# A change to a kernel

A Trainium2 kernel in raw Bass. Each change is traced through the code before it is run; then its result is given, and at the end why.

## The inputs

From the reference program:

~~~python
D_MODEL = 2048
BATCH = 1
SEQ = 256
DEPTH = 1
DEC_BATCH = 8
DEC_SEQ = 1
PAST_LEN = 256
PAGE_SIZE = 128
N_META = 16
SB_HEADS = 16
SB_HEAD_DIM = 64
D_ATTN = SB_HEADS * SB_HEAD_DIM
SB_SCALE = SB_HEAD_DIM ** -0.5
SB_BIAS_INIT = -7.0
Q_BLOCK = 128
D_CONV = D_MODEL // 2
CONV_WIDTH = 31
PEER_HEADS = 8
PEER_N_KEYS = 128
PEER_N_EXPERTS = PEER_N_KEYS * PEER_N_KEYS
PEER_QUERY_DIM = 256
PEER_HALF = PEER_QUERY_DIM // 2
PEER_TOPK = 16
PEER_TOKEN_CHUNK = 128
IN_COLS = 3 * D_ATTN + 2 * D_CONV + 2 * D_MODEL
SPLITS = (D_ATTN, 2 * D_ATTN, 3 * D_ATTN, 3 * D_ATTN + 2 * D_CONV, 3 * D_ATTN + 2 * D_CONV + D_MODEL)
RMS_EPS = 1e-6
LN_EPS = 1e-5
kernel_name = "hybrid_stickbreak_conformer_peer_step"
_drawn_inputs = setup_inputs
def setup_inputs(seed: int = 0) -> dict:
    key = jax.random.key(seed)
    ks = jax.random.split(key, 24)
    n_pages = PAST_LEN // PAGE_SIZE
    n_used = DEC_BATCH * n_pages
    n_pool = n_used + (n_used + 3) // 4
    f32 = jnp.float32
    def nrm(k, shape, scale):
        return jax.random.normal(k, shape, f32) * scale
    page_table = jax.random.permutation(ks[0], n_pool)[:n_used].reshape(DEC_BATCH, n_pages).astype(jnp.int32)
    return {
        'x_prompt': nrm(ks[1], (BATCH, SEQ, D_MODEL), 1.0),
        'x_sample': nrm(ks[2], (DEC_BATCH, DEC_SEQ, D_MODEL), 1.0),
        'cache_k': nrm(ks[3], (DEPTH, n_pool, PAGE_SIZE, SB_HEADS, SB_HEAD_DIM), 1.0),
        'cache_v': nrm(ks[4], (DEPTH, n_pool, PAGE_SIZE, SB_HEADS, SB_HEAD_DIM), 1.0),
        'state_conv': nrm(ks[5], (DEPTH, DEC_BATCH, CONV_WIDTH - 1, D_CONV), 0.5),
        'page_table': page_table,
        'meta_tokens': nrm(ks[6], (N_META, D_MODEL), 1.0),
        'norm_mix_g': 1.0 + nrm(ks[7], (DEPTH, D_MODEL), 0.02),
        'w_in': nrm(ks[8], (DEPTH, D_MODEL, IN_COLS), D_MODEL ** -0.5),
        'sb_bias': SB_BIAS_INIT + nrm(ks[22], (DEPTH, SB_HEADS), 0.1),
        'w_dw': nrm(ks[9], (DEPTH, CONV_WIDTH, D_CONV), CONV_WIDTH ** -0.5),
        'b_dw': nrm(ks[10], (DEPTH, D_CONV), 0.02),
        'conv_ln_g': 1.0 + nrm(ks[11], (DEPTH, D_CONV), 0.02),
        'conv_ln_b': nrm(ks[12], (DEPTH, D_CONV), 0.02),
        'w_branch_attn': nrm(ks[13], (DEPTH, D_ATTN, D_MODEL), D_ATTN ** -0.5),
        'w_branch_conv': nrm(ks[14], (DEPTH, D_CONV, D_MODEL), D_CONV ** -0.5),
        'w_out': nrm(ks[15], (DEPTH, D_MODEL, D_MODEL), D_MODEL ** -0.5),
        'norm_ffn_g': 1.0 + nrm(ks[16], (DEPTH, D_MODEL), 0.02),
        'w_query': nrm(ks[17], (DEPTH, D_MODEL, PEER_HEADS * PEER_QUERY_DIM), D_MODEL ** -0.5),
        'sub_keys': nrm(ks[18], (DEPTH, 2, PEER_N_KEYS, PEER_HALF), PEER_HALF ** -0.5),
        'expert_u': nrm(ks[19], (DEPTH, PEER_N_EXPERTS, D_MODEL), D_MODEL ** -0.5),
        'expert_v': nrm(ks[20], (DEPTH, PEER_N_EXPERTS, D_MODEL), 0.5 * PEER_HEADS ** -0.5),
        'norm_final_g': 1.0 + nrm(ks[21], (D_MODEL,), 0.02),
    }
def setup_inputs(seed=0):
    import zlib
    import numpy as np
    out = dict(_drawn_inputs(seed))
    spreads = {}
    factors = {'cache_k': 3.058,
     'cache_v': 2.873,
     'sb_bias': 8.0,
     'b_dw': 3.749,
     'conv_ln_g': 4.952,
     'conv_ln_b': 5.439,
     'w_branch_attn': 2.854,
     'norm_ffn_g': 4.301,
     'norm_final_g': 2.759}
    for name, (base, spread) in spreads.items():
        noise = np.random.default_rng([zlib.crc32(name.encode()), seed]).standard_normal(out[name].shape)
        drawn = base * np.exp(spread * noise) if base else spread * noise
        out[name] = __import__('jax').numpy.asarray(drawn.astype(out[name].dtype))
    for name, factor in factors.items():
        out[name] = (out[name] * factor).astype(out[name].dtype)
    return out
~~~

## The kernel

This version passes the check below. Parts that the changes do not touch are left out, as marked.

~~~python
from contextlib import ExitStack
import concourse.bass as bass
from concourse import mybir
F32 = mybir.dt.float32
F32R = mybir.dt.float32r
U32 = mybir.dt.uint32
I32 = mybir.dt.int32
ACT = mybir.ActivationFunctionType
ALU = mybir.AluOpType
AX_X = mybir.AxisListType.X
P = 128
D = 2048
KD = D // P
SEQ, DEC, META = 256, 8, 16
LIVE = SEQ + DEC
NT = LIVE + META
HEADS, HD = 16, 64
DA = HEADS * HD
KA = DA // P
DC = 1024
KC = DC // P
# ... lines 22 to 32 left out
PAIR_Q, PAIR_V, PAIR_GLU, PAIR_IN = 4, 12, 20, T_IN // 2
# ... lines 34 to 54 left out
def program(nc, ctx, weights, xT, gains, u_tiles, expert_v, v_rows, cache_k, cache_v, stateT, page_table, sb_bias,
# ... lines 56 to 69 left out
    ones = place("ones", at["ident"], [P, P])
    iota = place("iota", at["ones"], [P, P])
# ... lines 72 to 82 left out
    dw = place("dw", at["pen"], [P, KC, TAPS])
    cvec = place("cvec", at["dw"], [P, 3, KC])
# ... lines 85 to 102 left out
    yc = place("yc", at["x"], [P, KC, LIVE])
    attn = place("attn", at["yc"], [P, KA, LIVE])
    qkv = place("qkv", at["attn"], [P, 3 * KA, NT])
# ... lines 106 to 112 left out
    cv = place("cv", at["h_lo"], [P, KC, PADC + META + SEQ])
    st = place("st", at["cv"], [P, KC * DEC * PADC + PADC])
    sg = place("sg", at["st"], [P, NT])
    stp = place("stp", at["sg"], [P, DEC, PADC])
    stn = place("stn", at["stp"], [P, KC, DEC])
# ... lines 118 to 135 left out
    kvbd = place("kvbd", at["sp_hi"], [P, 2 * KA, GH * META])
# ... lines 137 to 155 left out
    QK = at["attn"]
    at_p = [place("at_hi", QK, [P, KA, LIVE], F32R), place("at_lo", QK + 8448, [P, KA, LIVE], F32R)]
    cv_p = [place("cv_hi", QK + 16896, [P, KC, LIVE], F32R), place("cv_lo", QK + 25344, [P, KC, LIVE], F32R)]
# ... lines 159 to 162 left out
    acc2 = place("acc2", at["work2"], [P, LIVE])
    rstd2 = place("rstd2", at["acc2"], [P, LIVE])
# ... lines 165 to 213 left out
    ps = ctx.enter_context(nc.psum_tensor("ps", [P, 8, 512], F32))
# ... lines 215 to 247 left out
    def split_lo(dve, q0, k):
        dve.wait_ge(hi_done, q0 + k + 2 * RAW + 1)
        dve.wait_ge(mm_done, q0 + k + 1)
        nc.vector.tensor_tensor(lo[k % SPLIT][:], raw_quarter(k), hi[k % SPLIT][:].bitcast(F32),
                                ALU.subtract).then_inc(lo_done, 1)
# ... lines 253 to 286 left out
    CALL = (None, 0, KC, KC + KD)
# ... lines 288 to 294 left out
    def pe_sum(pe, total, call, tiles, n):
        pe.wait_ge(sq_used, call + tiles)
        pe.matmul(ps[:, 7, 0:n], ones[:], total[:, 0:n], start=True, stop=True).then_inc(sum_ready, 1)
# ... lines 298 to 319 left out
    def norm_lo_part(dve, parts, slots, s, j, count, n):
        dve.wait_ge(norm_hi, count + 1)
        nc.vector.tensor_tensor(parts[1][:, j, 0:n], slots[:, s, 0:n], parts[0][:, j, 0:n].bitcast(F32),
                                ALU.subtract).then_inc(norm_lo, 1)
# ... lines 324 to 342 left out
    bd_made, bd_ready, at_hi, at_lo = sem("bd_made"), sem("bd_ready"), sem("at_hi"), sem("at_lo")
# ... lines 344 to 350 left out
    NG = HEADS // GH
    NP = DEC * PAGES
    NORM_AT = [1, 2, 3, 4, 5, 7, 8, 9, 10, 11, 13, 14, 15, 16, 17, 18]
    LATER = 3
    def norm_at(step):
        return NORM_AT.index(step) if step in NORM_AT else None
    GATE_TILES = 2 * (PAIR_IN - PAIR_GLU)
    ZERO_N = 2 * NK // GATE_TILES
    PAIR_K = PAIR_Q + 1
    PAIR_SOFT = PAIR_K + DEC
    PAIR_PAGES = PAIR_SOFT + 2
    Z_AFTER = [-1, 7, 15, 23]
    T_AFTER = [4, 12, 20, 28]
    O_AFTER = [6, 14, 22, 30]
    EARLY = 5
    tap_order = []
    for c in range(KC - 1):
        fresh = [(c, 0)] + [(c, k) for k in range(1, EARLY + 1)]
        older = [(c - 1, k) for k in range(EARLY + 1, 2 * EARLY + 1)] if c else []
        both = [fresh.pop(0)]
        while fresh or older:
            both += ([older.pop(0)] if older else []) + ([fresh.pop(0)] if fresh else [])
        tap_order.append(both)
    tap_order.append([(KC - 1, 0)])
    tap_at = {t: n for n, t in enumerate(t for part in tap_order for t in part)}
    rest = []
    for j in range(KC):
        left = [k for k in range(1, TAPS) if (j, k) not in tap_at]
        rest += [((m + 0.5) / len(left), j, k) for m, k in enumerate(left)]
    rest = [(j, k) for _, j, k in sorted(rest)]
# ... lines 381 to 387 stand in the diff
    def slot(i):
        return 2 * (i % 2) + i // 2
    def main_of(t, i):
        return t[:, 256 * slot(i):256 * slot(i) + 256]
    def last_of(t, i):
        return t[:, 1024 + P * slot(i):1024 + P * slot(i) + P]
    def main_bank(i):
        return ps[:, 2 + i % 2, 256 * (i // 2):256 * (i // 2) + 256]
    def last_bank(i):
        return ps[:, 4 + 2 * (i % 2), P * (i // 2):P * (i // 2) + P]
    def taps_of(t):
        ends = [min(TAPS_LEFT, sum(TAPS_IN[:n])) for n in (t, t + 1)]
        return range(*ends)
    with nc.Block() as block:
        @block.sync
        def _(sp):
            def first_quarter(n):
                s, r = n // 2, n % 2
                sp.dma_start(raw[:, s, QT * r:QT * r + QT].rearrange("p a b -> p (a b)"),
                             a_halves[s][:, QT * P * r:QT * P * (r + 1)]).then_inc(raw_in[s][r], 16)
            sp.dma_start(gain[:], gains).then_inc(gain_in, 16)
            for c in range(4):
                sp.dma_start(x[:, QT * c:QT * c + QT], xT[:, QT * c:QT * c + QT]).then_inc(x_in[c], 16)
                first_quarter(c)
            for n in range(4, 2 * RAW):
                first_quarter(n)
            for t, src in ((dw, w_dwT), (cvec, conv_vecs), (bias, sb_bias), (pages, page_table)):
                sp.dma_start(t[:], src).then_inc(vec_in, 16)
            sp.dma_start(st[:, 0:KC * DEC * PADC], stateT.rearrange("p j b t -> p (j b t)")).then_inc(vec_in, 16)
            def stream(first, last):
# ... lines 418 to 423 left out
            sp.dma_start(kvT.rearrange("(j p) t -> p j t", p=P), qkv[:, KA:3 * KA, :]).then_inc(kv_done, 16)
            stream(PAIR_V + 2, PAIR_GLU + 2)
            sp.wait_ge(conv_done, 3 * KC)
# ... lines 427 to 429 left out
            sp.dma_start(conv_s.rearrange("p j b t -> p (j b t)"), st[:, 1:KC * DEC * PADC + 1]).then_inc(kv_done, 16)
# ... lines 431 to 433 left out
        def _(pool):
            pool.sem_inc(tile_free[0], 1)
            pool.sem_inc(tile_free[1], 1)
            nc.gpsimd.memset(ones[:], 1.0).then_inc(fill0, 1)
# ... lines 438 to 445 left out
            for j in range(KC):
                nc.gpsimd.memset(cv[:, j, 0:PADC], 0.0).then_inc(const_ready, 1)
            pool.wait_ge(const_ready, 5 + KC)
# ... lines 449 to 472 left out
            pool.wait_ge(const_ready, 10 + KC)
# ... lines 474 to 503 left out
            for r in range(2):
                for odd in range(2):
                    c = 2 * META * odd + META * r
                    pool.wait_ge(bd_ready, 4 + 2 * r + odd)
                    nc.gpsimd.tensor_copy(
                        kvbd[HD * r:HD * r + HD].rearrange("p (j o) c -> p j o c", o=2)[:, :, odd, c:c + META],
                        qkv[HD * r:HD * r + HD, KA:3 * KA].rearrange("p (j o) t -> p j o t", o=2)[:, :, odd, LIVE:NT])\
# ... lines 511 to 516 left out
            nc.gpsimd.tensor_copy(st[:, PADC:PADC + KC * DEC * PADC].rearrange("p (q t) -> p q t", t=PADC)[:, :, 0],
                                  stn[:].rearrange("p j b -> p (j b)")).then_inc(st_new, 1)
        @block.scalar
        def _(act):
# ... lines 521 to 542 left out
            def hi_one(t, r):
                split_hi(act, 8 * (PAIR_GLU + t // 2), 4 * (t % 2) + AHEAD + r)
# ... lines 545 to 553 left out
            def gate_tile(t):
                for r in range(4):
                    hi_one(t, r)
# ... lines 557 to 592 left out
            for i in range(PAIR_V, PAIR_GLU):
# ... lines 594 to 600 left out
                for r in range(4):
# ... lines 602 to 608 left out
                    if i == PAIR_PAGES and r == 0:
# ... lines 610 to 617 left out
            for g in range(NG):
                t = Z_AFTER[g] + 1
                hi_one(t, 0)
                keep_z(g)
                hi_one(t, 1)
                abs_z(g)
                for r in (2, 3):
                    hi_one(t, r)
                hi_one(t + 1, 0)
                out(t)
                exp_z(g)
                for r in (1, 2, 3):
                    hi_one(t + 1, r)
                hi_one(t + 2, 0)
                out(t + 1)
                ln_z(g)
                for r in (1, 2, 3):
                    hi_one(t + 2, r)
                out(t + 2)
                hi_one(t + 3, 0)
                hi_one(t + 3, 1)
                act.wait_ge(sp_ready, 2 * (g + 1))
                nc.scalar.copy(sp_hi[:], e[:]).then_inc(sp_parts, 1)
                hi_one(t + 3, 2)
                hi_one(t + 3, 3)
                out(t + 3)
                for r in range(4):
                    hi_one(t + 4, r)
                    if r == 1:
                        act.wait_ge(vt_ready, g + 1)
                        nc.scalar.copy(vn[:].rearrange("p a j n -> p (a j n)"), ps[:, 5, :]).then_inc(vn_ready, 1)
                out(t + 4)
                hi_one(t + 5, 0)
                exp_t(g)
                for r in (1, 2, 3):
                    hi_one(t + 5, r)
                out(t + 5)
                if g == NG - 1:
                    act.wait_ge(z_ready, 2 * NG)
                    act.wait_ge(last_ready, 2 * NG)
                    act.wait_ge(zm_ready, NG)
                    act.wait_ge(o_done, 3)
# ... lines 660 to 670 stand in the diff
            pe.sem_inc(o_done, 1)
            pe.sem_inc(mm_done, SPLIT)
            pe.wait_ge(fill0, 3)
            for _ in range(5):
                pe.matmul(ps[:, 6, :].rearrange("p (a b) -> p a b", a=4), ones[:], spread(ones[:], 1, 4),
                          start=True, stop=True)
            pe_tile_follow(pe, 0, 0, h2, LIVE, raw_h_lo, 0)
            pe_tile(pe, 0, 1, h2, LIVE)
            for r in range(4):
                quarter_products(pe, 8, r, ps[:, 2, 0:LIVE], h2, QT * r, LIVE, r == 0, r == 3)
                if r == LATER - 1:
                    pe.wait_ge(x_sum, 3)
                    for j in range(QT):
                        m = pe.matmul(ps[:, 7, 0:NT], ones[:], sqs[:, j, :], start=j == 0, stop=j == QT - 1)
                    m.then_inc(sum_ready, 1)
            pe_tile(pe, 1, 1, h2, LIVE, 3)
            pe_pairs(pe, 2, PAIR_Q, h2, LIVE)
            pe.wait_ge(tile_free[0], PAIR_Q + 1)
            pe_tile_follow(pe, PAIR_Q, 0, h, NT, norm_lo, 0)
            pe.wait_ge(tile_free[1], PAIR_Q + 1)
            pe.wait_ge(const_ready, 10 + KC)
            for j in range(KA):
                m = pe.transpose(ps[0:DEC, 2 + j // 4, P * (j % 4):P * (j % 4) + P], qkv[:, j, SEQ:LIVE], ident[:])
            m.then_inc(q_tr, 1)
            pe_tile(pe, PAIR_Q, 1, h, NT)
            pe_pairs(pe, PAIR_Q + 1, PAIR_V, h, NT)
            def gate_tile(t):
                pe.wait_ge(tile_free[t % 2], PAIR_GLU + t // 2 + 1)
                pe_tile(pe, PAIR_GLU + t // 2, t % 2, h, LIVE)
            def head(g, i):
                r, j = HD * (i % 2), 2 * g + i // 2
                return qkv[r:r + HD, j], qkv[r:r + HD, KA + j]
            def values(g):
                pe.wait_ge(o_done, g + 1)
                for blk in range(2):
                    for j in range(2):
                        m = pe.transpose(ps[:, 5, P * (2 * blk + j):P * (2 * blk + j) + P], qkv[:, 2 * KA + 2 * g + j, P * blk:P * blk + P],
                                         ident[:])
                m.then_inc(vt_ready, 1)
                for j in range(2):
                    pe.transpose(ps[0:GH * META, 7, ZM + P * j:ZM + P * j + P], kvbd[:, KA + 2 * g + j, :],
# ... lines 712 to 760 left out
                              stop=False, skip_group_check=True)
                    for r in range(2):
                        i = 2 * j + r
                        o = ps[HD * r:HD * r + HD, 6, 256 * j:256 * j + 256]
                        pe.matmul(o, vn[:, 0, j, HD * r:HD * r + HD], main_of(e, i), start=False,
                                  stop=False, skip_group_check=True)
                        m = pe.matmul(o[:, P:256], vn[:, 1, j, HD * r:HD * r + HD], last_of(e, i),
                                      start=False, stop=True, skip_group_check=True)
                m.then_inc(o_ready, 1)
            def suffix_decode():
                pe.wait_ge(d_vec, 2)
                pe.matmul(ps[:, 6, 0:256], neg_tri[:], sd[:], start=True, stop=False)
                pe.matmul(ps[:, 6, 0:256].rearrange("p (b g h) -> p b g h", b=DEC, g=PAGES)[:, :, 0, :], neg_ones[:],
                          sd[:, :, 1, :], start=False, stop=True).then_inc(d_pe, 1)
            def page_outputs(q):
                for s in range(4):
                    pe.wait_ge(page_in[s], 16 * (4 + q + 1))
                for half in range(2):
                    for s in range(4):
                        m = pe.matmul(ps[32 * s:32 * s + 32, 2 + 2 * (q // 2) + half, :], epad[:, 4 * q + s, :],
                                      ring[:, s, 512 * half:512 * half + 512], start=q % 2 == 0, stop=q % 2 == 1)
                        if half:
                            m.then_inc(page_used, 1)
            def pick_heads(S):
                pe.wait_ge(vm_ready, S + 1)
                for j in range(KA):
                    m = pe.matmul(ps[:, 6, 8 * j + 4 * S:8 * j + 4 * S + 4], vm[S][:, P * j:P * j + P],
                                  sel[:].rearrange("p c w -> p (c w)"), start=True, stop=True)
                m.then_inc(dec_out, 1)
            for i in range(PAIR_V, PAIR_GLU):
# ... lines 791 to 802 stand in the diff
            pe.wait_ge(bd_ready, 8)
            values(0)
            scores(0)
            for t in range(GATE_TILES):
                gate_tile(t)
                if t in T_AFTER:
                    suffix_sums(T_AFTER.index(t))
                if t in O_AFTER:
                    if t == O_AFTER[0]:
                        pe.wait_ge(d_vec, 3)
                    outputs(O_AFTER.index(t))
                if t in Z_AFTER:
                    values(Z_AFTER.index(t))
                    scores(Z_AFTER.index(t))
        @block.vector
        def _(dve):
            dve.sem_inc(lo_done, 2 * RAW)
            dve.sem_inc(glu_done, 1)
            dve.wait_ge(gain_in, 16)
            for c in range(4):
                dve.wait_ge(x_in[c], 16)
                for j in range(QT * c, QT * c + QT):
                    dve.wait_ge(raw_h_hi, j + 1)
                    nc.vector.scalar_tensor_tensor(out=h2[1][:, j, :], in0=x[:, j, 0:LIVE], scalar=gain[:, 0, j:j + 1],
                                                   in1=h2[0][:, j, :].bitcast(F32), op0=ALU.mult,
                                                   op1=ALU.subtract).then_inc(raw_h_lo, 1)
                if c < AHEAD:
                    split_lo(dve, 0, c)
            def q_out(t):
                tile_done(dve, t // 2, t % 2)
# ... lines 833 to 882 left out
            dve.wait_ge(const_ready, 10 + KC)
# ... lines 884 to 935 left out
            dve.wait_ge(const_ready, 10 + KC)
            for i in range(PAIR_K, PAIR_GLU):
                b = i - PAIR_K
                for k in range(8):
                    split_lo(dve, 8 * i, AHEAD + k)
                    if b < DEC and k % 4 == 3:
                        page_products(b, k // 4)
                    last = 2 * b + k // 4 - 1
                    if 0 <= last < NP and k % 4 == 1:
                        page_sums(last // PAGES, last % PAGES)
                    if i == PAIR_SOFT and k == 2:
                        dve.wait_ge(zd_done, NP)
                        vchain(nc.vector.tensor_tensor(zd[:], zd[:], spread(spread(bias[:], 1, PAGES), 1, DEC),
                                                       ALU.add))
                        vwait(dve)
                        nc.vector.tensor_scalar(sd[:], zd[:], 0.0, None, ALU.max).then_inc(d_vec, 1)
                    if i == PAIR_SOFT + 1 and k == 0:
                        dve.wait_ge(d_act, 3)
                        dve.wait_ge(d_vec, 1)
                        nc.vector.tensor_tensor(sd[:], sd[:], ed[:], ALU.add).then_inc(d_vec, 1)
                    if i == PAIR_SOFT + 1 and k == 4:
                        dve.wait_ge(bd_ready, 4)
                        nc.vector.tensor_copy(neg_tri_r[:], neg_tri[:])
                        nc.vector.tensor_copy(neg_ones_r[:], neg_ones[:])
                        nc.vector.tensor_copy(selb_r[:], selb[:])
                        nc.vector.tensor_copy(tri16_r[:], tri16[:])
                        vchain(nc.vector.tensor_tensor(bm4[:], bias[0:GH * META].rearrange("p (g i) -> p g i", i=GH),
                                                       spread(m16[:], 1, NG), ALU.mult))
                        vwait(dve)
                        vchain(nc.vector.tensor_reduce(bm[:], bm4[:], AX_X, ALU.add))
                    if i == PAIR_PAGES and k == 1:
                        dve.wait_ge(d_pe, 1)
                        nc.vector.tensor_tensor(zd[:].rearrange("p b g h -> p (b g h)"), ps[:, 6, 0:256],
# ... lines 969 to 975 stand in the diff
                            early_tap(j, tp)
                if i >= PAIR_V:
                    glu_out(i - PAIR_V)
            def lo_one(t, r):
                split_lo(dve, 8 * (PAIR_GLU + t // 2), 4 * (t % 2) + AHEAD + r)
            def tap_tile(t):
                taps = taps_of(t)
                for r in range(4):
                    lo_one(t, r)
                    for o in taps[len(taps) * r // 4:len(taps) * (r + 1) // 4]:
                        one_tap(o)
            def state_conv(js):
                for j in js:
                    old = st[:, DEC * PADC * j:DEC * PADC * (j + 1)].rearrange("p (b t) -> p b t", t=PADC)
                    vchain(nc.vector.tensor_tensor(stp[:], old, spread(dw[:, j, 0:PADC], 1, DEC), ALU.mult))
                    vwait(dve)
                    vchain(nc.vector.tensor_reduce(yc[:, j, SEQ:LIVE], stp[:], AX_X, ALU.add))
                    vwait(dve)
            def state_newest():
                dve.sem_inc(st_free, 1)
                for j in range(KC):
                    vchain(nc.vector.scalar_tensor_tensor(out=yc[:, j, SEQ:LIVE], in0=stn[:, j, :],
                                                          scalar=dw[:, j, PADC:TAPS], in1=yc[:, j, SEQ:LIVE],
                                                          op0=ALU.mult, op1=ALU.add))
                vwait(dve)
                vchain(nc.vector.tensor_tensor(yc[:, :, SEQ:LIVE], yc[:, :, SEQ:LIVE], spread(cvec[:, 0, :], 2, DEC),
                                               ALU.add))
            def keep_values(g):
                dve.wait_ge(zm_ready, g + 1)
                nc.vector.tensor_scalar(z[0:GH * META, ZW:], ps[0:GH * META, 7, 0:ZM], bm[:, g:g + 1], None,
# ... lines 1006 to 1018 left out
            def softplus_lo(g, part_of):
                dve.wait_ge(sp_parts, 3 * g + 1)
                cols = ZCOLS[part_of]
                nc.vector.tensor_tensor(sp_lo[:, cols], e[:, cols], sp_hi[:, cols].bitcast(F32),
                                        ALU.subtract).then_inc(sp_parts, 1)
            def add_sums(g):
                zh = z[:, 0:ZW].rearrange("p (i c) -> p i c", i=3)
                dve.wait_ge(t_ready, g + 1)
                nc.vector.tensor_tensor(zh, ps[:, 2:5, :], zh, ALU.add).then_inc(t_added, 1)
                dve.wait_ge(tm_ready, g + 1)
                nc.vector.tensor_tensor(z[0:GH * META, ZW:], ps[0:GH * META, 7, 0:ZM], z[0:GH * META, ZW:],
                                        ALU.add).then_inc(t_added, 1)
            def keep_outputs(g):
                dve.wait_ge(o_ready, g + 1)
                nc.vector.tensor_copy(attn[:, 2 * g:2 * g + 2, 0:SEQ],
                                      ps[:, 6, :].rearrange("p (j t) -> p j t", j=2)).then_inc(o_done, 1)
            first_tap(KC - 1)
            dve.wait_ge(dec_out, 2)
            nc.vector.tensor_copy(attn[:, :, SEQ:LIVE], ps[:, 6, 0:KA * DEC].rearrange("p (j b) -> p j b", j=KA))\
                .then_inc(d_vec, 1)
            for t in range(GATE_TILES):
                taps = list(taps_of(t))
                if t - 1 in T_AFTER:
                    g = T_AFTER.index(t - 1)
                    lo_one(t, 0)
                    for o in taps[0:2]:
                        one_tap(o)
                    add_sums(g)
                    for r in (1, 2, 3):
                        lo_one(t, r)
                        for o in taps[2 * r:2 * r + 2]:
                            one_tap(o)
                elif t - 1 in Z_AFTER or t - 1 in O_AFTER:
                    lo_one(t, 0)
                    for o in taps[0:3]:
# ... lines 1054 to 1059 stand in the diff
                        mask_z(g)
                    lo_one(t, 1)
                    for o in taps[3:4]:
                        one_tap(o)
                    lo_one(t, 2)
                    for o in taps[4:len(taps) // 2 + 2]:
                        one_tap(o)
# ... lines 1067 to 1081 stand in the diff
                elif t - 4 in Z_AFTER:
# ... lines 1083 to 1089 stand in the diff
                else:
                    tap_tile(t)
                if t in STATE_AT:
                    state_conv([STATE_AT.index(t)])
                if t == STATE_AT[-1] + 4:
                    state_newest()
                if t == GATE_TILES - 3:
                    dve.wait_ge(at_hi, 1)
                    nc.vector.tensor_tensor(at_p[1][:, 0:KA // 2], attn[:, 0:KA // 2],
                                            at_p[0][:, 0:KA // 2].bitcast(F32), ALU.subtract).then_inc(at_lo, 1)
    cv_hi, cv_lo = sem("cv_hi"), sem("cv_lo")
    sig_done, x_back = sem("sig_done"), sem("x_back")
    mean_step, mu_ready, cen_done, nrm_done = sem("mean_step"), sem("mu_ready"), sem("cen_done"), sem("nrm_done")
    silu_done, t1_done, mixed_done, mx_hi = sem("silu_done"), sem("t1_done"), sem("mixed_done"), sem("mx_hi")
    mx_lo, x2_done, spill_done, acc_zero = sem("mx_lo"), sem("x2_done"), sem("spill_done"), sem("acc_zero")
    raw2_hi, raw2_lo, pool_go = sem("raw2_hi"), sem("raw2_lo"), sem("pool_go")
    sk_in, sc_ready, sc_done, dec_query = sem("sk_in"), sem("sc_ready"), sem("sc_done"), sem("dec_query")
    dec_scored = sem("dec_scored")
    half_scores = sem("half_scores")
    PAIR_CV = PAIR_IN + 4
    SIG = 4
    def mid_sync(sp):
        sp.dma_start(x[:], xT).then_inc(x_back, 16)
        def stream(first, last):
            with sp.Fori(first, last) as i:
                for s in range(RAW):
                    load_half(sp, 4 * i + s, s, a_halves[4 * i + s])
        stream(PAIR_IN + 1, PAIR_BR + 1)
        sp.wait_ge(at_lo, 2)
        sp.dma_start(skT, sub_keysT).then_inc(sk_in, 16)
        stream(PAIR_BR + 1, PAIR_OUT + 1)
        sp.wait_ge(x2_done, KD)
        sp.dma_start(x2_dram, x[:, :, 0:LIVE]).then_inc(spill_done, 16)
        stream(PAIR_OUT + 1, PAIR_QRY)
        for s in range(RAW):
            load_half(sp, 4 * PAIR_QRY + s, s, u_tiles[s])
        sp.wait_ge(spill_done, 16)
    def mid_gpsimd(pool):
        for j in range(1, KC):
            if j >= 2:
                pool.wait_ge(mean_step, j - 1)
            nc.gpsimd.tensor_tensor(acc2[:], yc[:, 0, :] if j == 1 else acc2[:], yc[:, j, :],
                                    ALU.add).then_inc(mean_step, 1)
        pool.wait_ge(mu_ready, 1)
        for j in range(1, KC):
            pool_sum(pool, acc2, work2, j, CALL[1], LIVE)
        pool.wait_ge(sum_ready, 2)
        nc.gpsimd.memset(acc2[:], 0.0).then_inc(acc_zero, 1)
        pool.wait_ge(acc_zero, 1)
        with pool.Fori(0, KD // 2) as i:
            for b in range(2):
                pool.wait_ge(sq_ready, CALL[2] + 2 * i + b + 1)
                pool.wait_ge(sq_used, CALL[2] + 2 * i + b)
                pool.sem_inc(pool_go, 1)
                nc.gpsimd.tensor_tensor(acc2[:], acc2[:], work2[:, b, :], ALU.add).then_inc(sq_used, 1)
    def mid_scalar(act):
        def sigmoid(q):
            t = slice(SIG * q, SIG * (q + 1))
            nc.scalar.activation(gates[:, t, :], gates[:, t, :], ACT.Sigmoid).then_inc(sig_done, 1)
        sigmoid(0)
        for m in range(32):
# ... lines 1151 to 1173 stand in the diff
            for b in range(2):
                four(split_hi, act, i, b)
                n = 2 * (i - PAIR_CV) + b
                act.wait_ge(mixed_done, n + 1)
                nc.scalar.copy(mx[0][:, bass.ds(2 * n, 2), :], gates[:, bass.ds(2 * n, 2), :]).then_inc(mx_hi, 1)
        with act.Fori(PAIR_BR, PAIR_OUT) as i:
            for b in range(2):
                four(split_hi, act, i, b)
                t = 2 * (i - PAIR_BR) + b
                act.wait_ge(x2_done, t + 1)
                act.sem_inc(act_go, 1)
                nc.scalar.activation(raw2[0][:, t, :], x[:, t, 0:LIVE], ACT.Copy, scale=gain[:, 1, bass.ds(t, 1)])\
                    .then_inc(raw2_hi, 1)
                act.wait_ge(sq_used, CALL[2] + t - 1)
                act.sem_inc(act_go, 1)
                nc.scalar.square(work2[:, b, :], x[:, t, 0:LIVE]).then_inc(sq_ready, 1)
        nc.scalar.activation(root2[:, 0:2], eps[:], ACT.Abs_reciprocal_sqrt)
        four(split_hi, act, PAIR_OUT, 0)
        split_hi(act, 8 * PAIR_OUT, 4 + AHEAD)
        act_root(act, root2, 3, D, 0, LIVE)
        for k in range(1, 4):
            split_hi(act, 8 * PAIR_OUT, 4 + AHEAD + k)
            if k < 3:
                norm_hi_part(act, h2, work2, k - 1, k - 1, CALL_N + k - 1, LIVE)
        with act.Fori(PAIR_OUT + 1, PAIR_QRY) as i:
            for b in range(2):
                j = 2 * (i - PAIR_OUT) + b
                for k in range(4):
                    split_hi(act, 8 * i, 4 * b + AHEAD + k)
# ... lines 1203 to 1224 stand in the diff
                pe.wait_ge(tile_free[b], i + 1)
                branch_tile(i, b, cv_p)
        pe.wait_ge(tile_free[0], PAIR_BR + 1)
        pe_tile_follow(pe, PAIR_BR, 0, mx, LIVE, mx_lo, 0)
        pe.wait_ge(tile_free[1], PAIR_BR + 1)
        pe_tile(pe, PAIR_BR, 1, mx, LIVE)
        pe_pairs(pe, PAIR_BR + 1, PAIR_OUT, mx, LIVE)
        def scores(i, b):
            pe.wait_ge(tile_free[b], i + 2)
            pe.wait_ge(sc_done, 2 * (i - PAIR_OUT) + b + 1)
            for t in range(RT):
                m = pe.matmul(ps[:, 2 + b, P * t:P * t + P], qry[:, b, P * t:P * t + P], skT[:, b, :],
                              start=True, stop=True)
            m.then_inc(sc_ready, 1)
        pe.wait_ge(sk_in, 16)
        pe.wait_ge(tile_free[0], PAIR_OUT + 1)
        pe_tile_follow(pe, PAIR_OUT, 0, raw2, LIVE, raw2_lo, 0)
        pe_sum(pe, acc2, CALL[2], KD, LIVE)
        def query_tile(i, b, at=3):
            pe.wait_ge(tile_free[b], i + 1)
            for r in range(4):
                if r == at:
                    scores(i if b else i - 1, 1 - b)
                quarter_products(pe, 8 * i, 4 * b + r, ps[:, b, 0:LIVE], raw2, QT * r, LIVE, r == 0, r == 3)
        query_tile(PAIR_OUT, 1, None)
        scores(PAIR_OUT, 0)
        with pe.Fori(PAIR_OUT + 1, PAIR_QRY) as i:
            for b in range(2):
                query_tile(i, b)
        pe.wait_ge(norm_lo, CALL_N + KD)
        pe.wait_ge(tile_free[0], PAIR_QRY + 1)
        for r in range(4):
            if r == 2:
                scores(PAIR_QRY - 1, 1)
            quarter_products(pe, 8 * PAIR_QRY, r, ps[:, 0, 0:LIVE], h2, QT * r, LIVE, r == 0, r == 3)
        pe.wait_ge(dec_query, 2 * PH)
        for q in range(2):
            m = pe.matmul(ps[0:PH * DEC, 4, NK * q:NK * q + NK], qdec[:, q].rearrange("p h t -> p (h t)"),
                          skT[:, q, :], start=True, stop=True)
        m.then_inc(dec_scored, 1)
    def mid_vector(dve):
# ... lines 1266 to 1286 stand in the diff
                b = n % 2
                tile_done(dve, PAIR_IN + n // 2, b)
                dve.wait_ge(sig_done, 2 * n // SIG + 1)
                nc.vector.tensor_tensor(gates[:, 2 * n:2 * n + 2, :], gates[:, 2 * n:2 * n + 2, :],
                                        ps[:, 2 * b:2 * b + 2, 0:LIVE], ALU.mult).then_inc(tile_free[b], 1)
        dve.wait_ge(sig_done, 2 * KD // SIG)
        dve.wait_ge(tile_free[0], PAIR_CV + 1)
        dve.wait_ge(tile_free[1], PAIR_CV + 1)
        with dve.Fori(PAIR_CV, PAIR_BR) as i:
            for b in range(2):
                four(split_lo, dve, i, b)
                n = 2 * (i - PAIR_CV) + b
                tile_done(dve, i, b)
                nc.vector.tensor_tensor(t2[:], gates[:, bass.ds(2 * n + KD, 2), :], ps[:, 2 * b:2 * b + 2, 0:LIVE],
                                        ALU.mult).then_inc(t1_done, 1)
                dve.wait_ge(t1_done, n + 1)
                nc.vector.tensor_tensor(gates[:, bass.ds(2 * n, 2), :], gates[:, bass.ds(2 * n, 2), :], t2[:],
                                        ALU.add).then_inc(mixed_done, 1)
                dve.sem_inc(tile_free[b], 1)
                dve.wait_ge(mx_hi, n + 1)
                nc.vector.tensor_tensor(mx[1][:, bass.ds(2 * n, 2), :], gates[:, bass.ds(2 * n, 2), :],
                                        mx[0][:, bass.ds(2 * n, 2), :].bitcast(F32), ALU.subtract)\
                    .then_inc(mx_lo, 2)
        dve.wait_ge(x_back, 16)
        with dve.Fori(PAIR_BR, PAIR_OUT) as i:
            for b in range(2):
                four(split_lo, dve, i, b)
                t = 2 * (i - PAIR_BR) + b
                tile_done(dve, i, b)
                nc.vector.tensor_tensor(x[:, t, 0:LIVE], x[:, t, 0:LIVE], ps[:, b, 0:LIVE], ALU.add)\
# ... lines 1317 to 1321 left out
                nc.vector.scalar_tensor_tensor(out=raw2[1][:, t, :], in0=x[:, t, 0:LIVE],
                                               scalar=gain[:, 1, bass.ds(t, 1)],
                                               in1=raw2[0][:, t, :].bitcast(F32), op0=ALU.mult,
                                               op1=ALU.subtract).then_inc(raw2_lo, 1)
# ... lines 1326 to 1415 left out
    def halves(eng, w_part, split, between, after_pass):
# ... lines 1417 to 1423 left out
        for p in range(2):
# ... lines 1425 to 1439 left out
            for i in range(LATE, NK // 8):
                for k in range(8):
                    if p == 0 or i < NK // 8 - 1 or k < 6:
                        half(p, i, k)
                    elif k == 6:
# ... lines 1445 to 1449 left out
    def experts_sync(sp):
# ... lines 1451 to 1471 left out
        for hd in range(PH):
            at_h, at_k = slice(DEC * hd, DEC * hd + DEC), slice(PK * hd, PK * hd + PK)
# ... lines 1474 to 1477 left out
        for g, n in enumerate(GROUPS):
            rows_of = slice(G_FIRST[g], G_FIRST[g] + n)
# ... lines 1480 to 1649 left out
    def experts_vector(dve):
# ... lines 1651 to 1661 left out
        def top16(rows, tiles, scores, out, q0, base):
# ... lines 1663 to 1682 left out
            ts = slice(0, tiles)
# ... lines 1684 to 1721 left out
        def weights_of(b):
            tiles, heads = TT if b == 0 else RT, slice(BATCH * b, BATCH * b + BATCH)
            return chosen[:, 2, 0:tiles, heads], sums[:, 0, 0:tiles, heads], sums[:, 1, 0:tiles, heads]
        def soft_first(b):
# ... lines 1726 to 1728 left out
            nc.vector.tensor_tensor(w, w, spread(top, 3, PK), ALU.subtract).then_inc(soft, 1)
# ... lines 1730 to 1737 left out
        def cells_of(b):
            heads = slice(BATCH * b, BATCH * b + BATCH)
# ... lines 1740 to 1765 left out
        top16(slice(0, DROWS), 1, shd, lambda q: chosen[0:DROWS, q, 2:3, 0:1, :], q0, 0)
# ... lines 1767 to 1770 left out
        for hd in range(PH):
# ... lines 1772 to 1780 left out
            top16(slice(0, P), RT, sh, lambda q: chosen[:, q, 0:RT, hd:hd + 1, :], q0, base)
# ... lines 1782 to 1815 left out
        def w_part(c, p, i, k):
# ... lines 1817 to 1819 left out
            nc.vector.tensor_tensor(parts[:, :, 1], W[:, chunk(i, k), :], parts[:, :, 0].bitcast(F32),
                                    ALU.subtract).then_inc(wlo_done, 2)
# ... lines 1822 to 1826 left out
        def weigh_rows(g):
            rows_of = slice(G_FIRST[g], G_FIRST[g] + GROUPS[g])
# ... lines 1829 to 1832 left out
        def between(p, i, k):
# ... lines 1834 to 1847 left out
            elif p == 0 and weighed_groups[0] and k % 2 == 0:
# ... lines 1849 to 1863 left out
            if p == 1 and static and i == LATE + 1 and k % 4 == 0:
                dve.wait_ge(fin_sq, HALF)
                t = slice(LIVE // 2 * (k // 4), LIVE // 2 * (k // 4 + 1))
# ... lines 1867 to 1929 left out
    def experts_tensor(pe):
# ... lines 1931 to 1972 left out
        pe.matmul(ps[:, bank(0), 0:LIVE], ones[:], total[:], start=True, stop=False)
        for j in range(HALF):
            pe.wait_ge(fin_sq, HALF + j // 2 + 1)
            m = pe.matmul(ps[:, bank(0), 0:LIVE], ones[:], half_sum[:, j, :], start=False, stop=j == HALF - 1)
# ... lines 1977 to 1998 left out
def build(nc, arrays):
# ... lines 2000 to 2004 left out
    outs = {"yT": (P, KD, LIVE), "kvT": (2 * DA, NT), "conv_p": (DC, TAPS - 1), "conv_s": (P, KC, DEC, TAPS - 1)}
# ... lines 2006 to 2011 left out
def kernel(**inputs):
# ... lines 2013 to 2024 left out
    order = list(range(3 * KA))
    for c in range(KC):
        order += [3 * KA + KC + c, 3 * KA + c]
    order += list(range(3 * KA + 2 * KC, T_IN))
# ... lines 2029 to 2058 left out
~~~

## The check

Each version is built for the chip and then run in the instruction-level simulator with its race detector on. The run must end, and the outputs must be finite and agree with the reference within bounds. A version can fail by a data race, a semaphore race, a deadlock, NaN or inf, wrong values, a read of memory that it has not written, or a refusal by the build. The simulator fills memory that was never written with NaN and refuses most reads of bytes that still belong to an earlier tile.

## Change 1, to the kernel above

~~~diff
--- before.py
+++ after.py
@@ -381,7 +381,7 @@
     TAPS_DONE = len(tap_at)
     tap_at.update({t: TAPS_DONE + n for n, t in enumerate(rest)})
     TAPS_LEFT = len(rest)
-    TAPS_IN = 3 * [7, 6, 6, 4, 4, 4, 6, 7] + [8, 8, 7, 5, 4, 4, 6, 2]
+    TAPS_IN = 3 * [7, 6, 4, 3, 6, 4, 7, 7] + [8, 8, 4, 4, 7, 5, 6, 2]
     STATE_AT = [1, 4, 6, 9, 12, 14, 17, 20]
     assert sum(TAPS_IN) >= TAPS_LEFT and len(STATE_AT) == KC
     ZCOLS = [slice(0, (ZW + ZM) // 2), slice((ZW + ZM) // 2, ZW + ZM)]
@@ -660,11 +660,12 @@
                     act.wait_ge(d_vec, 3)
                     nc.scalar.copy(at_p[0][:, 0:KA // 2], attn[:, 0:KA // 2]).then_inc(at_hi, 1)
                 gate_tile(t + 6)
-                for r in range(4):
-                    hi_one(t + 7, r)
+                hi_one(t + 7, 0)
                 if g == NG - 1:
                     act.wait_ge(o_done, NG + 1)
                     nc.scalar.copy(at_p[0][:, KA // 2:KA], attn[:, KA // 2:KA]).then_inc(at_hi, 1)
+                for r in (1, 2, 3):
+                    hi_one(t + 7, r)
                 out(t + 7)
         @block.tensor
         def _(pe):
@@ -791,12 +792,13 @@
                 for b in range(2):
                     pe.wait_ge(tile_free[b], i + 1)
                     pe_tile(pe, i, b, h, NT)
+                    if b == 0 and PAIR_PAGES + 2 <= i < PAIR_PAGES + 5:
+                        page_outputs(i - PAIR_PAGES - 1)
                 if i == PAIR_PAGES - 1:
                     suffix_decode()
                 if i == PAIR_PAGES:
                     pe.wait_ge(d_act, 5)
-                if PAIR_PAGES <= i < PAIR_PAGES + 4:
-                    page_outputs(i - PAIR_PAGES)
+                    page_outputs(0)
             pe.wait_ge(pick_done, 4)
             for S in range(2):
                 pick_heads(S)
@@ -969,7 +971,7 @@
                                                 zd[:].rearrange("p b g h -> p (b g h)"), ALU.add).then_inc(d_vec2, 1)
                     if i == PAIR_PAGES + 3 and k == 1:
                         page_heads(0)
-                    if i == PAIR_PAGES + 4 and k == 3:
+                    if i == PAIR_PAGES + 4 and k == 7:
                         page_heads(1)
                     if i > PAIR_V:
                         for j, tp in tap_order[i - 1 - PAIR_V][2 * k:2 * k + 2]:
@@ -1054,6 +1056,10 @@
                         one_tap(o)
                     if t - 1 in O_AFTER:
                         keep_outputs(O_AFTER.index(t - 1))
+                    if t == GATE_TILES - 1:
+                        dve.wait_ge(at_hi, 2)
+                        nc.vector.tensor_tensor(at_p[1][:, KA // 2:KA], attn[:, KA // 2:KA],
+                                                at_p[0][:, KA // 2:KA].bitcast(F32), ALU.subtract).then_inc(at_lo, 1)
                     if t - 1 in Z_AFTER:
                         g = Z_AFTER.index(t - 1)
                         keep_values(g)
@@ -1067,15 +1073,11 @@
                     lo_one(t, 3)
                     for o in taps[len(taps) // 2 + 2:]:
                         one_tap(o)
-                    if t == GATE_TILES - 1:
-                        dve.wait_ge(at_hi, 2)
-                        nc.vector.tensor_tensor(at_p[1][:, KA // 2:KA], attn[:, KA // 2:KA],
-                                                at_p[0][:, KA // 2:KA].bitcast(F32), ALU.subtract).then_inc(at_lo, 1)
                 elif t - 3 in Z_AFTER:
                     g = Z_AFTER.index(t - 3)
                     for r in range(4):
                         lo_one(t, r)
-                        for o in taps[2 * r:2 * r + 2]:
+                        for o in taps[r:r + 1]:
                             one_tap(o)
                         if r in (1, 2):
                             softplus(g, r - 1)
@@ -1083,7 +1085,7 @@
                     g = Z_AFTER.index(t - 4)
                     for r in range(4):
                         lo_one(t, r)
-                        for o in taps[2 * r:2 * r + 2]:
+                        for o in taps[r:r + 1]:
                             one_tap(o)
                         if r in (1, 2):
                             softplus_lo(g, r - 1)
@@ -1151,23 +1153,23 @@
             split_hi(act, 8 * (PAIR_IN + m // 8), m % 8 + AHEAD)
             if m in (0, 1):
                 sigmoid(1 + m)
-            if 4 <= m < 8:
-                for j in (2 * (m - 4), 2 * (m - 4) + 1):
+            if 5 <= m < 9:
+                for j in (2 * (m - 5), 2 * (m - 5) + 1):
                     act.wait_ge(cen_done, j + 1)
                     if j >= 4:
                         act.wait_ge(sq_used, CALL[1] + j - 3)
                     nc.scalar.square(work2[:, j % 4, :], yc[:, j, :]).then_inc(sq_ready, 1)
-            if m == 12:
+            if m == 13:
                 act_root(act, root2, 2, DC, 1, LIVE)
-            if 13 <= m < 18:
-                sigmoid(3 + m - 13)
-            if 18 <= m < 22:
-                for j in (2 * (m - 18), 2 * (m - 18) + 1):
+            if 14 <= m < 19:
+                sigmoid(3 + m - 14)
+            if 19 <= m < 23:
+                for j in (2 * (m - 19), 2 * (m - 19) + 1):
                     act.wait_ge(nrm_done, j + 1)
                     nc.scalar.activation(yc[:, j, :], yc[:, j, :], ACT.Silu, bias=cvec[:, 2, j:j + 1],
                                          scale=cvec[:, 1, j:j + 1]).then_inc(silu_done, 1)
-            if m in (23, 25):
-                js = slice(KC // 2 * ((m - 23) // 2), KC // 2 * ((m - 23) // 2 + 1))
+            if m in (24, 26):
+                js = slice(KC // 2 * ((m - 24) // 2), KC // 2 * ((m - 24) // 2 + 1))
                 act.wait_ge(silu_done, KC)
                 nc.scalar.copy(cv_p[0][:, js], yc[:, js]).then_inc(cv_hi, 1)
         with act.Fori(PAIR_CV, PAIR_BR) as i:
@@ -1203,22 +1205,27 @@
                     if k == 0:
                         norm_hi_part(act, h2, work2, b, j, CALL_N + j, LIVE)
     def mid_tensor(pe):
-        def branch_tile(i, b, rhs):
+        def branch_tile(i, b, rhs, behind_first=None):
             for r in range(4):
                 quarter_products(pe, 8 * i, 4 * b + r, ps[:, 2 * b + r // 2, 0:LIVE], rhs,
                                  QT * (r % 2), LIVE, r % 2 == 0, r % 2 == 1)
+                if r == 0 and behind_first:
+                    behind_first()
+        def mean_sum():
+            pe.wait_ge(mean_step, KC - 1)
+            pe.matmul(ps[:, 6, 0:LIVE], ones[:], acc2[:], start=True, stop=True).then_inc(mu_ready, 1)
         for n in range(8):
             i, b = PAIR_IN + n // 2, n % 2
             pe.wait_ge(tile_free[b], i + 1)
             if n == 0:
                 pe.wait_ge(at_lo, 2)
                 branch_tile(i, b, at_p)
-                pe.wait_ge(mean_step, KC - 1)
-                pe.matmul(ps[:, 6, 0:LIVE], ones[:], acc2[:], start=True, stop=True).then_inc(mu_ready, 1)
+            elif n == 1:
+                branch_tile(i, b, at_p, mean_sum)
+            elif n == 3:
+                branch_tile(i, b, at_p, lambda: pe_sum(pe, acc2, CALL[1], KC, LIVE))
             else:
                 branch_tile(i, b, at_p)
-            if n == 2:
-                pe_sum(pe, acc2, CALL[1], KC, LIVE)
         pe.wait_ge(cv_lo, 2)
         with pe.Fori(PAIR_CV, PAIR_BR) as i:
             for b in range(2):
@@ -1266,21 +1273,21 @@
         for m in range(32):
             n = m // 4
             split_lo(dve, 8 * (PAIR_IN + m // 8), m % 8 + AHEAD)
-            if m == 4:
+            if m == 5:
                 dve.wait_ge(mu_ready, 1)
-            if 4 <= m < 8:
-                for j in (2 * (m - 4), 2 * (m - 4) + 1):
+            if 5 <= m < 9:
+                for j in (2 * (m - 5), 2 * (m - 5) + 1):
                     nc.vector.scalar_tensor_tensor(out=yc[:, j, :], in0=ps[:, 6, 0:LIVE], scalar=-1.0 / DC,
                                                    in1=yc[:, j, :], op0=ALU.mult, op1=ALU.add)\
                         .then_inc(cen_done, 1)
-            if m == 13:
+            if m == 14:
                 dve_rstd(dve, LIVE, root2, rstd2, tmp2, 2, DC, 1)
-            if 14 <= m < 18:
-                for j in (2 * (m - 14), 2 * (m - 14) + 1):
+            if 15 <= m < 19:
+                for j in (2 * (m - 15), 2 * (m - 15) + 1):
                     nc.vector.tensor_tensor(yc[:, j, :], yc[:, j, :], rstd2[:], ALU.mult).then_inc(nrm_done, 1)
-            if m in (24, 26):
-                js = slice(KC // 2 * ((m - 24) // 2), KC // 2 * ((m - 24) // 2 + 1))
-                dve.wait_ge(cv_hi, (m - 24) // 2 + 1)
+            if m in (25, 27):
+                js = slice(KC // 2 * ((m - 25) // 2), KC // 2 * ((m - 25) // 2 + 1))
+                dve.wait_ge(cv_hi, (m - 25) // 2 + 1)
                 nc.vector.tensor_tensor(cv_p[1][:, js], yc[:, js], cv_p[0][:, js].bitcast(F32),
                                         ALU.subtract).then_inc(cv_lo, 1)
             if m % 4 == 3:
~~~

### Trace

1. Hunks in order.
 - `TAPS_IN`: per-tile tap counts.
 - Scalar: the second `at_hi` copy moves in front of `hi_one(31, 1..3)`.
 - Tensor: `page_outputs(1..3)` move behind the b=0 tile of pairs PAIR_PAGES+2..+4 (banks 2 to 5, `page_in`, `page_used`).
 - Vector: `page_heads(1)` moves from k=3 to k=7.
 - Vector: the second `at_lo` subtract moves up to just behind `keep_outputs(3)`.
 - Vector: tap slices become `taps[r:r + 1]` in two branches.
 - Scalar mid: steps move one m later.
 - Tensor mid: the mean matmul (bank 6) and `pe_sum` (bank 7) go behind quarter 0 of tiles 1 and 3.
 - Vector mid: steps move one m later.

2. Tap totals. T_IN = 9216/128 = 72, so PAIR_IN = 36 and GATE_TILES = 32. `tap_order` holds 6 + 6·11 + 1 = 73 taps, so 248 − 73 = 175 are left. The new row is 7+6+4+3+6+4+7+7 = 44, and the last row 8+8+4+4+7+5+6+2 = 44; the sum is 176 ≥ 175. Tile 31 still gets 175 − 174 = 1 tap. Is any tap dropped by a slice?
 - t = 2, 10, 18, 26: 4 taps; `taps[r:r+1]` for r = 0..3 covers 4.
 - t = 3, 11, 19: 3 taps; t = 27: 4. Covered.
 - t = 5, 13, 21: 4 taps; t = 29: 5. `[0:2]` plus `[2r:2r+2]` reaches 8.
 - t = 0, 8, 16, 7, 15, 23: 7 taps; 24: 8. `[0:3]`, `[3:4]`, `[4:5]`, `[5:]` for 7 and `[4:6]`, `[6:]` for 8. Tile 31 takes its one tap in `[0:3]`.
 - The others use `tap_tile`, whose quarters tile the whole range.
 Each tap runs once, and the order of `rest` is unchanged. The body of `one_tap` is left out; its argument is still the absolute index.

3. Can the early `at_hi` copy and `at_lo` subtract form a cycle at t = 31? Scalar runs `hi_one(31, 0)`, then waits `o_done` ≥ 5 (1 from the Tensor preset, 4 from `keep_outputs`). Vector runs `lo_one(31, 0)`, which needs only that hi quarter, up to three taps, then `keep_outputs(3)`, which waits `o_ready` 4. Tensor issues `outputs(3)` behind `gate_tile(30)`, whose quarters and free bank come from Scalar and Vector work before tile 31. Vector then waits `at_hi` ≥ 2, met by the copy that Scalar issues straight after its wait. Only then come the quarters (31, 1..3) on both sides. There is no cycle.

4. Is the data of that pair ordered? `keep_outputs(3)` writes attn 6..7 and the subtract reads attn 4..7 on the same engine. The Trainium skill's VectorE page says program order alone does not make such a read safe. Here the chain is `keep_outputs` → `o_done` 5 → Scalar copy → `at_hi` 2 → subtract, each increment on completion. The decode columns of attn come under Scalar's earlier `act.wait_ge(d_vec, 3)`, which precedes the copy.

5. What do the moved writes overwrite? at_hi's second half is QK+4224..8448; at_lo's is QK+12672..16896. qkv rows are 1120 bytes, so these lie in q rows 3..7 and k rows 11..15; V starts at 17920. The readers of q and k are `scores(3)`. Scalar waits `z_ready` 2·NG, `last_ready` 2·NG and `zm_ready` NG before the first copy, thus before the second, and `at_hi` carries this to Vector. The moved quarters supplied no order for these bytes.

6. Page outputs. PAIR_SOFT = 13 and PAIR_PAGES = 15; the loop is i = 12..19. At i = 15 `page_outputs(0)` runs behind `d_act` 5; at i = 17, 18, 19 the condition gives q = 1, 2, 3. All four run once and in order. Does the longer gap spoil accumulation? q = 0, 1 use banks 2 and 3; q = 2, 3 use 4 and 5. Between q = 0 and 1 the printed PE work is projection tiles and no `suffix_decode` (that is i = 14). The four s write separate 32-partition quadrants, so a start clears only its own.

7. Does Vector meet a cycle there? `page_heads(0)` is at i = 18, k = 1, and q = 1 now lies behind tile (17, 0), whose quarters are long split. `page_heads(1)` is at i = 19, k = 7; q = 3 needs tile (19, 0), quarters 0..3, all split by k = 3 at the latest. Tile (19, 1)'s quarters are also split by then. At k = 7 the tap slice `[14:16]` of 11 entries is empty. The waits in `page_heads` and the page loader are left out; the number and order of `page_used` increments, four per q, stay the same.

8. Does a later write hit banks 4 and 5 under `page_heads(1)`? `values(0)` writes bank 5 with `o_done` ≥ 1 already met by the preset. Before it, `pick_heads(1)` waits `vm_ready` ≥ 2, which the page heads feed, and its place in front of `values(0)` has not moved. Vector reaches its `dec_out` wait only after `page_heads(1)`, so that is no cycle either.

9. Mean. Tile 1 (b = 1) writes bank 2 in quarter 0, leaving its group open; `mean_sum` writes bank 6 with start. The Trainium skill's PSUM page confines a start's clearing to the output's own bank and quadrants, so bank 2 survives. The wait `mean_step` ≥ 7 depends on Pool alone. Vector at m = 5 waits `mu_ready`; Tensor needs quarter 4, split by m = 4 at the latest, and tile 1's bank pair, free since the gate phase. Pool overwrites acc2 only after `mu_ready`.

10. Sum of squares. `pe_sum` behind quarter 12 waits `sq_used` ≥ 8. Scalar's squares are at m = 5..8, fed by `cen_done` from Vector at m = 5..8 with matching j. Tile 3's free bank comes from Vector at m = 7. Scalar reads the sum at m = 13; pe_sum needs nothing from Scalar past quarter 12's split. Bank 7 differs from tile 3's open bank.

11. The remaining chain: Scalar root m = 13, Vector rstd m = 14 after its split needs Scalar's m = 14 split, which follows the root and waits on nothing from rstd. Norms at Vector m = 15..18 precede silu at Scalar m = 19..22. Copies at Scalar m = 24, 26 precede Vector m = 25, 27. `sigmoid(3..7)` at m = 14..18 makes 8 in all; tile 6 at m = 27 needs 4. `cv_lo` reaches 2 before Tensor's wait after tile 7.

12. Forecast: no fault follows from the printed lines. The riskiest new access is the early at_lo subtract reading attn behind `keep_outputs(3)`, closed by `dve.wait_ge(at_hi, 2)` through `act.wait_ge(o_done, NG + 1)`. The residual risk is the unseen page loader against the later `page_outputs`. A pass is expected.

Verdict before the run: it passes the check (chance of passing: 86 in 100).

### Result

The version passed the check.

## Why change 1 passed

A near version deadlocked:

~~~text
DeadlockException: Deadlock detected!
simulate(): machine quiescent with 30 timeline(s) still parked — deadlock:
  core 0 I-1811: parked on SemWait { wait: SyncWait { sync_type: semaphore, id: 186, ant_name: Some("o_done"), wait_mode: sem_ge_imm, wait_value: Some(5), wait_reg: None }, receive_overhead_ns: 8 }
  core 0 I-5509: parked on SemWait { wait: SyncWait { sync_type: semaphore, id: 108, ant_name: Some("hi_done"), wait_mode: sem_ge_imm, wait_value: Some(296), wait_reg: None }, receive_overhead_ns: 29 }
[cut]
~~~

From that version to this one:

~~~diff
--- before.py
+++ after.py
@@ -661,8 +661,9 @@
                     nc.scalar.copy(at_p[0][:, 0:KA // 2], attn[:, 0:KA // 2]).then_inc(at_hi, 1)
                 gate_tile(t + 6)
+                hi_one(t + 7, 0)
                 if g == NG - 1:
                     act.wait_ge(o_done, NG + 1)
                     nc.scalar.copy(at_p[0][:, KA // 2:KA], attn[:, KA // 2:KA]).then_inc(at_hi, 1)
-                for r in range(4):
+                for r in (1, 2, 3):
                     hi_one(t + 7, r)
                 out(t + 7)
~~~

The easiest place to break is Scalar's new order at g == 3, where t + 7 = 31. Vector's tile 31 begins with `lo_one(t, 0)`, whose `dve.wait_ge(hi_done, q0 + k + 2 * RAW + 1)` needs the quarter from Scalar's `hi_one(31, 0)`. Only after that comes `keep_outputs(3)`, which raises `o_done` to 5 (Tensor's 1 plus four). Scalar waits for that 5 in `act.wait_ge(o_done, NG + 1)`. The line that keeps it right is `hi_one(t + 7, 0)`, issued before this wait.

The near version had all four `hi_one(31, r)` behind the wait. Its message shows a park on `o_done` 5, the value of Scalar's wait, and a park on `hi_done` 296, a value that Vector's `lo_one(31, 0)` waits for. The count fits: 8·35 + 4 + AHEAD + 2·RAW + 1 = 285 + 11 with RAW 4 and AHEAD 3; both values are inferred, not printed.

Once that quarter is split, `keep_outputs(3)` runs, Scalar copies and raises `at_hi` to 2, and Vector's moved `dve.wait_ge(at_hi, 2)` is met without `hi_one(31, 1..3)`. The kernel before the change placed all four quarters ahead of the wait, so this cycle was absent.

The rule comes from the code and the message: a queue parked on a semaphore issues nothing later, so what the other engine needs first must precede the wait.

On a chip. No chip run of this version is shown, and a pass in the simulator leaves that open.

The trace in hindsight. Step 3 decided it: it put `hi_one(31, 0)` before Scalar's `o_done` wait and `keep_outputs(3)` behind `lo_one(31, 0)`; the near version lacked the first of these and had the second. Its "which needs only that hi quarter" is too narrow: `split_lo` also has `dve.wait_ge(mm_done, q0 + k + 1)`, which Tensor raises.

Step 5 is false: "The readers of q and k are `scores(3)`". Rows 8 to 15 are also read by the `kvT` store from `qkv[:, KA:3 * KA, :]` and Pool's `kvbd` copies, and rows 3 to 5 and 11 to 13 by `scores(1)` and `scores(2)`.

Steps 7 and 8 rest on left-out bodies; "which the page heads feed" is a guess. The pass settles the page loader and the overwritten rows for the simulator.

To carry over. When a copy with a cross-engine wait is moved ahead of split work on one queue, check whether the engine that must satisfy the wait first needs one of the splits now behind it; here it needed exactly `hi_one(31, 0)`.
